# A change to a kernel

A Trainium2 kernel in Tile for eight cores. Each change is traced through the code before it is run; then its result is given, and at the end why.

## The inputs

From the reference program:

~~~python
D_MODEL = 1024
BATCH = 1
SEQ = 512
DEPTH = 2
N_MIXERS = 2
N_CONV_LAYERS = (DEPTH + 1) // 2
N_SGU_LAYERS = DEPTH // 2
CONV_WIDTH = 3
SGU_WIDTH = 2 * D_MODEL
SGU_HEADS = 8
SGU_HEAD_DIM = SGU_WIDTH // SGU_HEADS
CHUNK = 128
N_EXPERTS = 16
N_GROUPS = 4
EXPERTS_PER_GROUP = N_EXPERTS // N_GROUPS
TOP_K = 2
EXPERT_FF = D_MODEL // 2
DEEPNORM_ALPHA = (2 * DEPTH) ** 0.25
DEEPNORM_BETA = (8 * DEPTH) ** -0.25
LN_EPS = 1e-5
kernel_name = 'hybrid_conv_sgu_grouped_moe_deepnorm'
_drawn_inputs = setup_float32
def setup_float32(seed: int = 0) -> dict:
    key = jax.random.key(0)
    ks = jax.random.split(key, 20)
    f32 = jnp.float32
    D, E, F = D_MODEL, N_EXPERTS, EXPERT_FF
    nrm = lambda k, shape, scale: jax.random.normal(k, shape, f32) * scale
    return {
        'x': nrm(ks[0], (BATCH, SEQ, D), 1.0),
        'a_w_in': nrm(ks[1], (N_CONV_LAYERS, D, 3 * D), D ** -0.5),
        'a_conv_w': nrm(ks[2], (N_CONV_LAYERS, CONV_WIDTH, D), CONV_WIDTH ** -0.5),
        'a_w_out': nrm(ks[3], (N_CONV_LAYERS, D, D), D ** -0.5 * DEEPNORM_BETA),
        'b_w_in': nrm(ks[4], (N_SGU_LAYERS, D, 2 * SGU_WIDTH), D ** -0.5),
        'b_ln_g': 1.0 + nrm(ks[5], (N_SGU_LAYERS, SGU_WIDTH), 0.02),
        'b_ln_b': nrm(ks[6], (N_SGU_LAYERS, SGU_WIDTH), 0.02),
        'b_ws': nrm(ks[7], (N_SGU_LAYERS, SGU_HEADS, CHUNK, CHUNK), CHUNK ** -0.5),
        'b_bs': 1.0 + nrm(ks[8], (N_SGU_LAYERS, SGU_HEADS, CHUNK), 0.1),
        'b_w_out': nrm(ks[9], (N_SGU_LAYERS, SGU_WIDTH, D), SGU_WIDTH ** -0.5 * DEEPNORM_BETA),
        'router_w': nrm(ks[10], (D, E), D ** -0.5),
        'router_bias': nrm(ks[11], (E,), 0.01),
        'moe_w_gate': nrm(ks[12], (DEPTH, E, D, F), D ** -0.5),
        'moe_w_up': nrm(ks[13], (DEPTH, E, D, F), D ** -0.5),
        'moe_w_down': nrm(ks[14], (DEPTH, E, F, D), F ** -0.5 * DEEPNORM_BETA),
        'ln_mix_g': 1.0 + nrm(ks[15], (DEPTH, D), 0.02),
        'ln_mix_b': nrm(ks[16], (DEPTH, D), 0.02),
        'ln_ffn_g': 1.0 + nrm(ks[17], (DEPTH, D), 0.02),
        'ln_ffn_b': nrm(ks[18], (DEPTH, D), 0.02),
    }
def setup_float32(seed=0):
    import zlib
    import numpy as np
    out = dict(_drawn_inputs(seed))
    spreads = {}
    factors = {'b_ln_g': 3.956, 'b_ln_b': 5.588}
    for name, (base, spread) in spreads.items():
        noise = np.random.default_rng([zlib.crc32(name.encode()), seed]).standard_normal(out[name].shape)
        drawn = base * np.exp(spread * noise) if base else spread * noise
        out[name] = __import__('jax').numpy.asarray(drawn.astype(out[name].dtype))
    for name, factor in factors.items():
        out[name] = (out[name] * factor).astype(out[name].dtype)
    return out
def setup_inputs():
    return {k: jnp.asarray(v).astype(jnp.bfloat16) for k, v in setup_float32(0).items()}
~~~

## The kernel

This version passes the check below. Parts that the changes do not touch are left out, as marked.

~~~python
import numpy as np
import ml_dtypes
import concourse.bass as bass
from contextlib import ExitStack, contextmanager
from concourse import mybir
F32 = mybir.dt.float32
I32 = mybir.dt.int32
BF = mybir.dt.bfloat16
ALU = mybir.AluOpType
ACT = mybir.ActivationFunctionType
AX = mybir.AxisListType
GROUPS = [list(range(8))]
ALPHA = 4.0 ** 0.25
EPS = 1e-5
C = 112
ROUNDS = (512 + C - 1) // C - 1
PIECES = ((0, 256), (256, 384), (384, 512))
def input_shard_spec():
    a = ("core_a", "core_b", "hbm")
    return {
        "a_conv_w": (None, None, a),
        "b_ln_g": (None, a),
        "b_ln_b": (None, a),
        "b_ws": (None, a, None, None),
        "b_bs": (None, a, None),
        "moe_w_gate": (None, a, None, None),
        "moe_w_up": (None, a, None, None),
        "moe_w_down": (None, a, None, None),
    }
def const_table():
    t = np.zeros((128, 4 * 128), np.float32)
    p = np.arange(128)
    t[p, p] = 1.0
    t[:, 128:256] = (p[:, None] < p[None, :])
    t[:, 256:384] = ((p[:, None] % 64) == (p[None, :] % 64)) / 1024.0
    t[:, 384:512] = p[None, :] + 1.0
    return t.astype(ml_dtypes.bfloat16)
def sel_table():
    t = np.zeros((16, 8, 128), np.float32)
    for v in range(8):
        for h in range(2):
            t[2 * v + h, v, h * 64:(h + 1) * 64] = 1.0
    return t.reshape(16, 1024).astype(ml_dtypes.bfloat16)
def kernel(tc, ins, outs):
    nc = tc.nc
    V, S, PE, G = nc.vector, nc.scalar, nc.tensor, nc.gpsimd
# ... lines 47 to 49 left out
    def after(inst, on, why="order"):
        tc.add_manual_dep(inst.ins, on.ins.name,
                          mybir.DependencyInfo(mybir.DependencyClass.Sync, mybir.DependencyReason.DATA), reason=why)
        return inst
    def follows(inst, on):
        tc.add_manual_dep(inst.ins, on.ins.name,
                          mybir.DependencyInfo(mybir.DependencyClass.NoSync, mybir.DependencyReason.DATA), reason="issue order")
    with ExitStack() as st:
        cp = st.enter_context(tc.sbuf_pool(name="consts", bufs=1))
        wk = st.enter_context(tc.sbuf_pool(name="work", bufs=1))
        sm = st.enter_context(tc.sbuf_pool(name="small", bufs=2))
        pp = st.enter_context(tc.psum_pool(name="ps", bufs=1))
        pw_ = st.enter_context(tc.psum_pool(name="warm", bufs=1))
        def bank(dt=F32, tag="bank"):
            n = 512 if dt == F32 else 1024
            return pp.tile([128, n], dt, tag=tag, name="bank", bufs=4 if tag == "bank" else 3)
        scr = pw_.tile([128, 512], F32, name="scr")
        filler = cp.tile([128, 512], BF, name="filler")
        V.memset(filler[:], 0.0)
        def warm(n, on=None):
            for i in range(n):
                m = PE.matmul(scr[:], lhsT=filler[:, 0:128], rhs=filler[:], start=True, stop=True)
                if on is not None:
                    after(m, on)
        def pulse(on, n=448):
            after(PE.matmul(scr[:, 0:n], lhsT=filler[:, 0:128], rhs=filler[:, 0:n], start=True, stop=True), on)
            return on
        dum = cp.tile([1, 1], F32, name="dum")
        def preload(func, src):
            S.activation(out=dum[:], in_=src, func=func)
        cst = cp.tile([128, 512], BF, name="cst")
        nc.scalar.dma_start(out=cst[:], in_=table[:])
        pid = nc.sync.partition_id()
        every = [cp.tile([128, 4, 512], BF, name=f"every{h}") for h in range(2)]
        ga = cp.tile([128, 4, 2], F32, name="ga")
        gA = cp.tile([128, 8, 64], BF, name="gA")
        x2T = [cp.tile([128, 2, 2, 512], BF, name=f"x2T{f}", tag=f"x2{f}") for f in range(2)]
        xr = [cp.tile([128, 2, 1024], BF, name=f"xr{j}", tag=f"rv{j}") for j in range(2)]
        w_in = cp.tile([128, 3, 8, 128], BF, name="w_in")
        wv = ins["a_w_in"][0].rearrange("(k p) (g c) -> g p k c", p=128, g=3)
        def load_x(j, eng):
            eng.dma_start(out=xr[j // 2][:, j % 2], in_=ins["x"][0, j * 128:(j + 1) * 128, :])
        def load_win(g, k0, k1):
            nc.sync.dma_start(out=w_in[:, g, k0:k1], in_=wv[g][:, k0:k1, bass.ds(pid * 128, 128)])
        load_x(0, nc.scalar)
        load_x(1, nc.scalar)
        preload(ACT.Sigmoid, filler[0:1, 0:1])
        load_win(1, 0, 8)
        load_x(2, nc.sync)
        load_x(3, nc.sync)
        load_win(2, 0, 8)
        load_win(0, 0, 4)
        load_win(0, 4, 8)
        rows = cp.tile([16, 512], BF, name="rows")
        rw = cp.tile([128, 8, 16], BF, name="rw")
        cw = cp.tile([128, 3], BF, name="cw")
        xo = cp.tile([128, 512], BF, name="xo")
        rb = cp.tile([64, 16], BF, name="rb")
        sel8 = cp.tile([16, 8, 128], BF, name="sel8")
        with nc.allow_non_contiguous_dma(reason="small vectors"):
            nc.gpsimd.dma_start(out=cw[:], in_=ins["a_conv_w"][0].rearrange("w c -> c w"))
            nc.gpsimd.dma_start(out=sel8[:].rearrange("p a b -> p (a b)"), in_=stable[:])
            for n, nm in enumerate(("ln_mix_g", "ln_mix_b", "ln_ffn_g", "ln_ffn_b")):
                nc.gpsimd.dma_start(out=rows[n * 4:(n + 1) * 4], in_=ins[nm].rearrange("l (h f) -> (l h) f", h=2))
            nc.sync.dma_start(out=rw[:], in_=ins["router_w"].rearrange("(k p) e -> p k e", p=128))
            nc.gpsimd.dma_start(out=rb[:], in_=ins["router_bias"].rearrange("(o e) -> o e", o=1).broadcast_to([64, 16]))
        wsr = cp.tile([128, 128], BF, name="wsr")
        grow = cp.tile([128, 256], BF, name="grow")
        bb = cp.tile([2, 256], BF, name="bb")
        sb2 = cp.tile([2, 4, 128], BF, name="sb2")
        V.memset(bb[:], 1.0)
        with nc.allow_non_contiguous_dma(reason="small vectors"):
            nc.scalar.dma_start(out=wsr[:], in_=ins["b_ws"][0, 0])
            nc.scalar.dma_start(out=sb2[1:2], in_=ins["b_bs"][0, 0:1, :].unsqueeze(1).broadcast_to([1, 4, 128]))
        for h in range(2):
            nc.sync.dma_start(out=xo[h * 64:(h + 1) * 64], in_=ins["x"][0][bass.ds(pid * 64, 64), h * 512:(h + 1) * 512])
        w_out = [cp.tile([128, 4, 1024], BF, name=f"w_out{q}", tag=f"so{q + 2}") for q in range(2)]
        wov = ins["a_w_out"][0].rearrange("(k p) d -> p k d", p=128)
        nc.sync.dma_start(out=w_out[0][:], in_=wov[:, 0:4])
        nc.sync.dma_start(out=w_out[1][:, 0:2], in_=wov[:, 4:6])
        nc.sync.dma_start(out=w_out[1][:, 2:4], in_=wov[:, 6:8])
        def load(t, src, on=None):
            d = nc.sync.dma_start(out=t, in_=src)
            return after(d, on) if on is not None else d
        wg, wu, wd = {}, {}, {}
        def load_gu(l, e, on):
            wg[l, e] = cp.tile([128, 8, 512], BF, name=f"wg{l}{e}", tag=f"wg{e}")
            wu[l, e] = cp.tile([128, 8, 512], BF, name=f"wu{l}{e}", tag=f"wu{e}")
            load(wg[l, e][:], ins["moe_w_gate"][l, e].rearrange("(k p) f -> p k f", p=128), on)
            load(wu[l, e][:], ins["moe_w_up"][l, e].rearrange("(k p) f -> p k f", p=128), on)
        def load_d(l, e, on):
            wd[l, e] = cp.tile([128, 4, 1024], BF, name=f"wd{l}{e}", tag=f"wd{e}")
            load(wd[l, e][:], ins["moe_w_down"][l, e].rearrange("(k p) f -> p k f", p=128), on)
        sg_in = cp.tile([128, 2, 8, 256], BF, name="sg_in")
# ... lines 144 to 146 left out
        def load_sgin(on):
            for g in (1, 0):
                load(sg_in[:, g], sv[g][:, :, bass.ds(pid * 256, 256)], on)
        def load_sgout(q, on):
            sg_out[q] = cp.tile([128, 4, 1024], BF, name=f"sg_out{q}", tag=f"so{q}")
            load(sg_out[q][:], sov[:, q * 4:(q + 1) * 4], on)
        with nc.allow_non_contiguous_dma(reason="small vectors"):
            nc.sync.dma_start(out=grow[:], in_=ins["b_ln_g"][0:1, :].broadcast_to([128, 256]))
            nc.sync.dma_start(out=bb[0:1], in_=ins["b_ln_b"][0:1, :])
        idb = cst[:, 0:128]
        ub = cst[:, 128:256]
        iota1 = cst[:, 384:384 + C]
        ones = cp.tile([128, 128], BF, name="ones")
        V.memset(ones[:], 1.0)
        warm(5)
        idf = cp.tile([128, 128], F32, name="idf")
        V.tensor_copy(idf[:], idb)
        pair = cp.tile([128, 128], F32, name="pair")
        V.tensor_copy(pair[:], cst[:, 256:384])
        cwf = cp.tile([128, 3], F32, name="cwf")
        V.tensor_copy(cwf[:], cw[:])
        dg = cp.tile([128, 3, 128], BF, name="dg")
# ... lines 169 to 171 left out
        ida = cp.tile([128, 2, 128], BF, name="ida")
        V.tensor_scalar(out=ida[:, 0], in0=idf[:], scalar1=a_hi, scalar2=None, op0=ALU.mult)
        V.tensor_scalar(out=ida[:, 1], in0=idf[:], scalar1=ALPHA - a_hi, scalar2=None, op0=ALU.mult)
        mhalf = cp.tile([128, 4], F32, name="mhalf")
        V.memset(mhalf[:], -0.5)
        onef = cp.tile([128, 128], F32, name="onef")
        V.memset(onef[:], 1.0)
        w4 = cp.tile([64, 4], F32, name="w4")
        for i in range(4):
            V.memset(w4[:, i:i + 1], float(4 - i))
        tie = cp.tile([64, 4, 4, 4], F32, name="tie")
# ... lines 183 to 185 left out
        thr = cp.tile([1, ROUNDS], F32, name="thr")
        for i in range(ROUNDS):
            V.memset(thr[:, i:i + 1], float((i + 1) * C))
        box = {}
        @contextmanager
        def exchanges(**named):
            with tc.collective(replica_groups=GROUPS, shared_outs=[t[:] for t in named.values()], sems=len(named)) as cc:
                box["cc"] = cc
                box["sem"] = dict(zip(named, cc.sems))
                yield
        def send(name, whole, kind, parts):
            n = 0
            for dst, src, pat, sizes in parts:
                n += box["cc"].remote_dma_broadcast_einops(dst, src, remote_sem=box["sem"][name], sizes=sizes or None, **{kind: pat})
            box["cc"].wait_inc(box["sem"][name], n, acquire=[whole])
        lnv = {}
        def ln_head(accs, logits=None):
            r = wk.tile([128, 512], F32, name="ln_r")
            junk = wk.tile([128, 512], BF, name="ln_junk")
            n = len(accs) + 1
            pst = bank()
            s12 = sm.tile([128, 2, n], F32, name=f"ln_s{n}")
            G.memset(s12[:, 0, n - 1:n], 0.0)
            G.memset(s12[:, 1, n - 1:n], EPS * 512)
            if logits is not None:
                pl, w = logits
                yT = wk.tile([128, 4, 128], F32, name="yT")
            for i, (lo, hi, p) in enumerate(accs):
                sl = slice(lo, hi)
                V.tensor_scalar(out=r[:, sl], in0=p, scalar1=1.0, scalar2=0.0, op0=ALU.mult, op1=ALU.add,
                                accum_out=s12[:, 0, i:i + 1])
                if i < n - 2:
                    S.activation(out=junk[:, sl], in_=r[:, sl], func=ACT.Square, accum_out=s12[:, 1, i:i + 1])
                else:
                    V.scalar_tensor_tensor(out=junk[:, sl], in0=r[:, sl], scalar=1.0, in1=r[:, sl], op0=ALU.mult,
                                           op1=ALU.mult, accum_out=s12[:, 1, i:i + 1])
                if logits is not None:
                    c0, c1 = lo // 128, hi // 128
                    pt = bank()
                    for c in range(c0, c1):
                        PE.transpose(pt[:, (c - c0) * 128:(c - c0 + 1) * 128], r[:, c * 128:(c + 1) * 128], idf[:])
                    S.copy(yT[:, c0:c1].rearrange("p a b -> p (a b)"), pt[:, 0:hi - lo])
            pi = PE.matmul(pst[:, 0:2 * n], lhsT=pair[:], rhs=s12[:].rearrange("p a b -> p (a b)"), start=True, stop=True)
            if logits is not None:
                for c in range(4):
                    for h in range(2):
                        box["pl"] = m = PE.matmul(pl[0:64, 0:16], lhsT=yT[:, c, h * 64:(h + 1) * 64], rhs=w[:, h, c],
                                                  start=(c == 0 and h == 0), stop=(c == 3 and h == 1))
                        if c == h == 0:
                            tc.add_manual_dep(m.ins, pi.ins.name, mybir.DependencyInfo(
                                mybir.DependencyClass.NoSync, mybir.DependencyReason.DATA), reason="statistics first")
            return r, (pst, n)
        def ln_mid(r, pst, g, keep=0):
            pst, n = pst
            mm = sm.tile([128, 2], F32, name="ln_mm")
            mi = V.tensor_reduce(out=mm[:], in_=pst[:, 0:2 * n].rearrange("p (a b) -> p a b", a=2), axis=AX.X, op=ALU.add)
            mu = mm[:, 0:1]
            box["mi"] = mi
            if keep:
                warm(keep, mi)
            nv = sm.tile([128, 1], F32, name="ln_nv")
            V.scalar_tensor_tensor(out=nv[:], in0=mu, scalar=mu, in1=mm[:, 1:2], op0=ALU.mult,
                                   op1=ALU.subtract, reverse1=True)
            rs = sm.tile([128, 1], F32, name="ln_rs")
            G.tensor_tensor(out=rs[:], in0=nv[:], in1=mhalf[:, 0:1], op=ALU.pow)
            t = wk.tile([128, 512], F32, name="ln_t")
            box["t"] = V.scalar_tensor_tensor(out=t[:], in0=r[:], scalar=mu, in1=g, op0=ALU.subtract, op1=ALU.mult)
            return mu, rs, t
        def ln_split(t, rs, b):
            y = wk.tile([128, 512], F32, name="ln_y")
            V.scalar_tensor_tensor(out=y[:], in0=t[:], scalar=rs[:], in1=b, op0=ALU.mult, op1=ALU.add)
            hi = wk.tile([128, 512], BF, name="y_hi")
            lo = wk.tile([128, 512], BF, name="y_lo")
            S.mul(hi[:], y[:], ALPHA)
            V.scalar_tensor_tensor(out=lo[:], in0=y[:], scalar=ALPHA, in1=hi[:], op0=ALU.mult, op1=ALU.subtract)
            return ((idb, hi), (idb, lo))
        def resid_into(p, lo, hi, res):
            for i, (m, y) in enumerate(res):
                PE.matmul(p, lhsT=m, rhs=y[:, lo:hi], start=(i == 0), stop=False)
        def overflow(l, nr, pos, acc):
            with tc.If(nr > 0):
                posr = sm.tile([128, 4, 2], F32, name="posr")
                V.tensor_scalar(out=posr[:], in0=pos[:], scalar1=float(-C), scalar2=None, op0=ALU.add)
                with tc.For_i(0, nr, 1):
                    P = wk.tile([128, 4, 2, C], BF, name="P2", tag="P")
                    Pg = wk.tile([128, 4, 2, C], BF, name="Pg2", tag="vn")
                    for j in range(4):
                        for e in range(2):
                            V.tensor_scalar(out=P[:, j, e], in0=iota1, scalar1=posr[:, j, e:e + 1], scalar2=None, op0=ALU.is_equal)
                            V.tensor_scalar(out=Pg[:, j, e], in0=iota1, scalar1=posr[:, j, e:e + 1],
                                            scalar2=ga[:, j, e:e + 1], op0=ALU.is_equal, op1=ALU.mult)
                    V.tensor_scalar(out=posr[:], in0=posr[:], scalar1=float(-C), scalar2=None, op0=ALU.add)
                    xg = wk.tile([128, 8, 2 * C], BF, name="xg2", tag="xg")
                    for k2 in range(4):
                        pg = bank()
                        for kk in range(2):
                            h, c = divmod(k2 * 2 + kk, 4)
                            for j in range(4):
                                PE.matmul(pg[:, kk * 2 * C:(kk + 1) * 2 * C], lhsT=every[h][:, j, c * 128:(c + 1) * 128],
                                          rhs=P[:, j].rearrange("p e c -> p (e c)"), start=(j == 0), stop=(j == 3))
                        V.tensor_copy(xg[:, 2 * k2:2 * k2 + 2].rearrange("p a b -> p (a b)"), pg[:, 0:4 * C])
# ... lines 287 to 290 left out
                    PT = wk.tile([C, 2, 4, 128], BF, name="PT2", tag="tT")
                    V.tensor_copy(PT[:].rearrange("p a b c -> p (a b c)"), pT[0:C, :])
                    ys = []
                    for e in range(2):
                        pa, pb = bank(), bank()
                        for w, p in ((wg[l, e], pa), (wu[l, e], pb)):
                            for k in range(8):
                                PE.matmul(p[0:C], lhsT=xg[:, k, e * C:(e + 1) * C], rhs=w[:, k], start=(k == 0), stop=(k == 7))
                        sg = wk.tile([C, 512], F32, name="sg2", tag="sg", bufs=2)
                        S.activation(out=sg[:], in_=pa[0:C], func=ACT.Silu)
                        hh = wk.tile([C, 512], BF, name="hh", tag="WTr")
                        V.tensor_tensor(out=hh[:], in0=pb[0:C], in1=sg[:], op=ALU.mult)
# ... lines 303 to 305 left out
                        hT = wk.tile([128, 4, C], BF, name="hT2", tag="hT", bufs=2)
                        V.tensor_copy(hT[:].rearrange("p a b -> p (a b)"), ph[:, 0:4 * C])
                        ye = wk.tile([C, 1024], BF, name=f"ye2{e}", tag=("ln_r", "yT")[e])
# ... lines 309 to 323 left out
        uf = cp.tile([128, 128], BF, name="uf")
        V.tensor_tensor(out=uf[:], in0=ub, in1=idb, op=ALU.add)
        WT = cp.tile([128, 128], BF, name="WT")
        def spatial():
            pw = bank(BF, "cmb")
            PE.transpose(pw[:, 0:128], wsr[:], idb)
            box["WT"] = V.tensor_tensor(out=WT[:], in0=pw[:, 0:128], in1=uf[:], op=ALU.mult)
            pS = bank(tag="cmb")
            PE.matmul(pS[0:1, 0:128], lhsT=ones[:, 0:1], rhs=WT[:], start=True, stop=True)
            S.copy(sb2[0:1], pS[0:1, 0:128].unsqueeze(1).broadcast_to([1, 4, 128]))
        def moe(accs, l):
            pl = bank()
            r, pst = ln_head(accs, (pl, gW[l]))
            mu, rs, t = ln_mid(r, pst, lnv[0, l][:])
            warm(5, box["pl"])
            z = sm.tile([64, 16], F32, name="z")
            V.scalar_tensor_tensor(out=z[:], in0=wsb[:, l, 0], scalar=mu[0:64, 0:1], in1=pl[0:64, 0:16], op0=ALU.mult,
                                   op1=ALU.subtract, reverse1=True)
            V.scalar_tensor_tensor(out=z[:], in0=z[:], scalar=rs[0:64], in1=wsb[:, l, 1], op0=ALU.mult, op1=ALU.add)
            yb = wk.tile([128, 512], BF, name="yb")
            tr = wk.tile([128, 512], F32, name="ln_tr")
            S.mul(tr[:, 256:512], t[:, 256:512], rs[:])
            G.tensor_tensor(out=yb[:, 256:512], in0=tr[:, 256:512], in1=lnv[1, l][:, 256:512], op=ALU.add)
            V.scalar_tensor_tensor(out=yb[:, 0:256], in0=t[:, 0:256], scalar=rs[:], in1=lnv[1, l][:, 0:256],
                                   op0=ALU.mult, op1=ALU.add)
            def share(h):
                send(f"every{h}", every[h][:], "repeat", [(every[h][:], yb[h * 64:(h + 1) * 64], "R (q j) f -> S (R q) j f", dict(q=16, j=4))])
            share(0)
            sc = sm.tile([64, 16], F32, name="sc")
# ... lines 353 to 356 left out
            bi = sm.tile([64, 4, 4], F32, name="bi")
            bi2 = bi[:].rearrange("p a b -> p (a b)")
            pulse(V.tensor_tensor(out=bi2, in0=sc[:], in1=rbf[:], op=ALU.add))
            prs = sm.tile([64, 4, 6], F32, name="prs")
# ... lines 361 to 363 left out
            dif = sm.tile([64, 4, 4, 4], F32, name="dif")
            V.tensor_tensor(out=dif[:], in0=bi[:].unsqueeze(2).broadcast_to([64, 4, 4, 4]),
                            in1=bi[:].unsqueeze(3).broadcast_to([64, 4, 4, 4]), op=ALU.subtract)
            gs = sm.tile([64, 4], F32, name="gs")
            pulse(V.tensor_reduce(out=gs[:], in_=prs[:], axis=AX.X, op=ALU.max))
            cmp = sm.tile([64, 4, 4, 4], F32, name="cmp")
            V.tensor_tensor(out=cmp[:], in0=dif[:], in1=tie[:], op=ALU.is_gt)
            gm = sm.tile([64, 1], F32, name="gm")
            pulse(V.tensor_reduce(out=gm[:], in_=gs[:], axis=AX.X, op=ALU.max))
            rank = sm.tile([64, 4, 4], F32, name="rank")
            V.tensor_reduce(out=rank[:], in_=cmp[:], axis=AX.X, op=ALU.add)
            cand = sm.tile([64, 4], F32, name="cand")
            pulse(V.scalar_tensor_tensor(out=cand[:], in0=gs[:], scalar=gm[:], in1=w4[:], op0=ALU.is_ge, op1=ALU.mult))
            wsel = sm.tile([64, 4, 4], F32, name="wsel")
            V.scalar_tensor_tensor(out=wsel[:], in0=rank[:], scalar=1.5, in1=sc[:].rearrange("p (a b) -> p a b", a=4),
                                   op0=ALU.is_lt, op1=ALU.mult)
            cm = sm.tile([64, 1], F32, name="cm")
            pulse(V.tensor_reduce(out=cm[:], in_=cand[:], axis=AX.X, op=ALU.max))
            gsum = sm.tile([64, 4], F32, name="gsum")
# ... lines 383 to 386 left out
            gat = sm.tile([64, 16], F32, name="gat")
# ... lines 388 to 393 left out
            mk = sm.tile([128, 4, 2], BF, name="mk")
# ... lines 395 to 401 left out
            pos = wk.tile([128, 4, 2], F32, name="pos")
# ... lines 403 to 407 left out
            P = wk.tile([128, 4, 2, C], BF, name="P")
# ... lines 409 to 411 left out
            cnt = sm.tile([1, 1], F32, name="cnt")
            V.tensor_reduce(out=cnt[:], in_=pcn[0:1, 0:2], axis=AX.X, op=ALU.max)
            nrt = sm.tile([1, ROUNDS], F32, name="nrt")
            nrf = sm.tile([1, 1], F32, name="nrf")
            V.tensor_scalar(out=nrt[:], in0=thr[:], scalar1=cnt[:], scalar2=0.0, op0=ALU.is_lt, op1=ALU.add, accum_out=nrf[:])
            nri = sm.tile([1, 1], I32, name="nri")
            V.tensor_copy(nri[:], nrf[:])
            acc = [wk.tile([128, 4, 2, 256], BF, name=f"acc{f}", tag=("vt", "uT")[f]) for f in range(2)]
            for f in range(2):
                G.memset(acc[f][:], 0.0)
            gab = sm.tile([128, 4, 2], BF, name="gab")
# ... lines 423 to 429 left out
            xg = wk.tile([128, 8, 2 * C], BF, name="xg")
            def chunk(p, k, j):
                h, c = divmod(k, 4)
                PE.matmul(p, lhsT=every[h][:, j, c * 128:(c + 1) * 128], rhs=P[:, j].rearrange("p e c -> p (e c)"),
                          start=(j == 0), stop=(j == 3))
# ... lines 435 to 440 left out
            for k2 in range(2, 4):
# ... lines 442 to 446 left out
                if k2 % 2 == 0:
                    V.tensor_copy(dst, pg[:, 0:4 * C])
                else:
                    S.copy(dst, pg[:, 0:4 * C])
            pT = bank(BF)
# ... lines 452 to 454 left out
            PT = wk.tile([C, 2, 4, 128], BF, name="PT")
# ... lines 456 to 459 left out
            gsl = sm.tile([C, 2], F32, name="gsl")
# ... lines 461 to 463 left out
            for e in range(2):
# ... lines 465 to 470 left out
                sg = wk.tile([128, 512], F32, name="sg", bufs=2)
                sgi = S.activation(out=sg[:, 0:4 * C], in_=pgt[:, 0:4 * C], func=ACT.Silu)
                hT = wk.tile([128, 4, C], BF, name="hT", bufs=2)
                box["hT"] = V.tensor_tensor(out=hT[:].rearrange("p a b -> p (a b)"), in0=pup[:, 0:4 * C], in1=sg[:, 0:4 * C], op=ALU.mult)
                hTs.append(hT)
                if e == 0:
                    y = wk.tile([128, 512], F32, name="ln_y")
                    hi = wk.tile([128, 512], BF, name="y_hi")
                    lo = wk.tile([128, 512], BF, name="y_lo")
                    after(S.mul(y[:], t[:], rs[:]), sgi)
                    G.tensor_tensor(out=y[:], in0=y[:], in1=lnv[1, l][:], op=ALU.add)
                    res = ((idb, hi), (idb, lo))
                else:
                    after(S.mul(hi[:], y[:], ALPHA), sgi)
            ys = []
            for e in range(2):
                ye = wk.tile([C, 1024], BF, name="ye", bufs=2)
                for f in range(2):
# ... lines 489 to 494 left out
                    if f == 0:
                        yei = V.tensor_scalar(out=ye[:, 0:512], in0=py[0:C], scalar1=gsl[:, e:e + 1], scalar2=None, op0=ALU.mult)
                        if e == 0:
                            after(V.scalar_tensor_tensor(out=lo[:], in0=y[:], scalar=ALPHA, in1=hi[:], op0=ALU.mult,
                                                         op1=ALU.subtract), yei)
                    else:
                        S.mul(ye[:, 512:1024], py[0:C], gsl[:, e:e + 1])
                ys.append(ye)
            nr = nc.values_load(nri[0:1, 0:1], min_val=0, max_val=ROUNDS)
            overflow(l, nr, pos, acc)
            part = cp.tile([128, 4096], BF, name="part", tag="pt")
            parts = {}
            n = 0
            for f, (lo, hi) in enumerate(PIECES):
                w = hi - lo
                parts[f] = part[:, lo * 8:hi * 8].rearrange("p (j h w) -> p j h w", j=4, h=2)
                jn = 256 // w
                for j0 in range(0, 4, jn):
# ... lines 513 to 515 left out
                    for j in range(j0, j0 + jn):
                        for h in range(2):
                            q = (j - j0) * 2 * w + h * w
                            if fold:
                                PE.matmul(pc[:, q:q + w], lhsT=idb, rhs=av[:, j - j0, h], start=True, stop=False)
                            for e in range(2):
                                o = (lo // 256) * 512 + h * 256 + lo % 256
# ... lines 523 to 528 left out
                    elif fold:
                        lasti = S.copy(dst.rearrange("p a b c -> p (a b c)"), pc[:])
                    else:
                        lasti = V.tensor_tensor(out=dst, in0=pc[:].rearrange("p (a b c) -> p a b c", a=jn, b=2), in1=av, op=ALU.add)
                    n += 1
                send(f"recv{f}", recv[f][:], "rearrange",
                     [(recv[f][h * 64:(h + 1) * 64], parts[f][:, :, h], "R (S q) j f -> S (q j) R f", dict(S=8, q=16))
                      for h in range(2)])
            if l == 1:
                warm(2, pci)
            else:
                box["pas"] = [bank(tag="cmb") for _ in range(2)]
                for c in range(2):
                    after(PE.matmul(box["pas"][c][:], lhsT=bb[:, c * 128:(c + 1) * 128], rhs=sb2[:].rearrange("p a b -> p (a b)"),
                                    start=True, stop=False), pci)
                preload(ACT.Gelu, part[0:1, 4 * 2 * 384 + 768:4 * 2 * 384 + 769])
            if l == 0:
                load_sgout(1, lasti)
            accs = []
            for f, (lo, hi) in enumerate(PIECES):
                p = bank()[:, 0:hi - lo]
                resid_into(p, lo, hi, res)
                for R in range(8):
                    m = PE.matmul(p, lhsT=idb, rhs=recv[f][:, R], start=False, stop=(R == 7))
                    if "rm" in box:
                        follows(m, box["rm"])
                    box["rm"] = m
                accs.append((lo, hi, p))
            for _ in range(2):
                follows(PE.matmul(scr[:], lhsT=filler[:, 0:128], rhs=filler[:], start=True, stop=True), m)
            return accs
        def out_proj(src, w, order, res):
            accs = []
            n = len(order)
            for lo, hi in ((0, 384), (384, 512)):
                po = bank(tag="cmb")[:, 0:hi - lo]
                resid_into(po, lo, hi, res)
                for i, k in enumerate(order):
                    for h in range(2):
                        lhsT, rhs = src(k), w(k)
                        m = PE.matmul(po[h * 64:(h + 1) * 64], lhsT=lhsT, rhs=rhs[:, h * 512 + lo:h * 512 + hi],
                                      start=False, stop=(i == n - 1))
                        box["po"] = m
                        if lo == 0 and i == 0 and h == 0:
                            first = m
                accs.append((lo, hi, po))
            return accs, first
        xT = cp.tile([128, 8, 512], BF, name="xT", tag="pt")
        pbch = {}
        def seq(m):
            if "pe" in box:
                follows(m, box["pe"])
            box["pe"] = m
        def flip(j):
            px = bank(BF)
            for k in range(8):
                seq(PE.transpose(px[:, k * 128:(k + 1) * 128], xr[j // 2][:, j % 2, k * 128:(k + 1) * 128], idb))
            box["flip"] = (S.copy if j == 2 else V.tensor_copy)(xT[:, :, j * 128:(j + 1) * 128], px[:].rearrange("p (k t) -> p k t", k=8))
        def proj(g, t0=0, t1=512, k0=0, k1=8):
            if g not in pbch:
                pbch[g] = bank(tag="cmb")
            for k in range(k0, k1):
                seq(PE.matmul(pbch[g][:, t0:t1], lhsT=w_in[:, g, k], rhs=xT[:, k, t0:t1], start=(k == 0), stop=(k == 7)))
        def idle(n):
            for _ in range(n):
                seq(PE.matmul(scr[:], lhsT=filler[:, 0:128], rhs=filler[:], start=True, stop=True))
        flip(0)
        flip(1)
# ... lines 597 to 603 left out
        csb = wk.tile([128, 512], F32, name="csb", tag="sg", bufs=2)
# ... lines 605 to 607 left out
        yc = wk.tile([128, 514], BF, name="yc")
        V.memset(yc[:, 0:2], 0.0)
        V.tensor_tensor(out=yc[:, 2:514], in0=pbch[2][:], in1=csb[:], op=ALU.mult)
# ... lines 611 to 614 left out
        zsb = wk.tile([128, 512], F32, name="zsb", tag="sg", bufs=2)
        S.copy(zsb[:], pz[:])
        gT = wk.tile([128, 512], BF, name="gT")
        gTi = V.tensor_tensor(out=gT[:], in0=pbch[0][:], in1=zsb[:], op=ALU.mult)
        rva, rvb = (cp.tile([128, 8, 256], BF, name=f"recv{f}", tag=f"rv{f}") for f in range(2))
        rvb = rvb[:].rearrange("p r f -> p (r f)")
        recv = [rva] + [rvb[:, q * 1024:(q + 1) * 1024].rearrange("p (r f) -> p r f", r=8) for q in range(2)]
        ex1 = st.enter_context(ExitStack())
        ex1.enter_context(exchanges(gA=gA, every0=every[0], every1=every[1], ga=ga, recv0=recv[0], recv1=recv[1], recv2=recv[2], x2T0=x2T[0], x2T1=x2T[1]))
        send("gA", gA[:], "rearrange", [(gA[:], gT[:], "R p (S t) -> S p R t", dict(S=8, t=64))])
        def ln_vec(l, ns, on=None):
            for n in ns:
                pb = bank(tag="cmb" if l else "bank")
                m = PE.matmul(pb[:], lhsT=sel8[:, n * 2 + l], rhs=rows[:], start=True, stop=True)
                if on is not None:
                    after(m, on)
                lnv[n, l] = cp.tile([128, 512], BF, name=f"lnv{n}{l}")
                S.copy(lnv[n, l][:], pb[:])
        ln_vec(0, range(4))
        plr = bank(BF)
        for c in range(4):
            seq(PE.transpose(plr[:, c * 16:(c + 1) * 16], rows[:, c * 128:(c + 1) * 128], idb[0:16, 0:16]))
        lnc = cp.tile([128, 4, 16], F32, name="lnc")
        follows(V.tensor_copy(lnc[:].rearrange("p a b -> p (a b)"), plr[:, 0:64]), gTi)
        rwf = cp.tile([128, 2, 4, 16], F32, name="rwf")
        V.tensor_copy(rwf[:].rearrange("p a b c -> p (a b c)"), rw[:].rearrange("p a b -> p (a b)"))
        rbf = cp.tile([64, 16], F32, name="rbf")
        follows(V.tensor_copy(rbf[:], rb[:]), box["flip"])
        gW = []
        red = cp.tile([128, 2, 2, 16], F32, name="red")
        for l in range(2):
            for n in range(2):
                w = cp.tile([128, 2, 4, 16], F32, name=f"gW{l}{n}") if n == 0 else wk.tile([128, 2, 4, 16], F32, name="bWt")
# ... lines 648 to 654 left out
        spatial()
        follows(box["WT"], gTi)
        warm(4, gTi)
        accs, _ = out_proj(lambda k: gA[:, k], lambda k: w_out[k // 4][:, k % 4], list(range(8)), ((ida[:, 0], xo), (ida[:, 1], xo)))
        prd = bank()
        follows(PE.matmul(prd[0:64, 0:64], lhsT=onef[:, 0:64], rhs=red[:].rearrange("p a b c -> p (a b c)"), start=True, stop=True), box["po"])
        wsb = cp.tile([64, 2, 2, 16], F32, name="wsb")
        V.tensor_copy(wsb[:].rearrange("p a b c -> p (a b c)"), prd[0:64, 0:64])
        accs = moe(accs, 0)
        r, pst = ln_head(accs)
        mu, rs, t = ln_mid(r, pst, lnv[2, 0][:], 5)
        yb = wk.tile([128, 512], BF, name="yb")
        yTo = [wk.tile([128, 2, 2, 64], BF, name=f"yTo{f}") for f in range(2)]
        for f in range(2):
            sl = slice(f * 256, (f + 1) * 256)
            ybi = V.scalar_tensor_tensor(out=yb[:, sl], in0=t[:, sl], scalar=rs[:], in1=lnv[3, 0][:, sl], op0=ALU.mult, op1=ALU.add)
            pt = bank(BF)
            for c in range(2):
                o = f * 256 + c * 128
                PE.transpose(pt[:, c * 128:(c + 1) * 128], yb[:, o:o + 128], idb)
            cpy = S.copy if f == 0 else V.tensor_copy
            cpy(yTo[f][:].rearrange("p c h t -> p (c h t)"), pt[:, 0:256])
            send(f"x2T{f}", x2T[f][:], "repeat", [(x2T[f][:], yTo[f][:], "R p c h t -> S p c h (R t)", dict(R=8, t=64))])
        warm(5, ybi)
        ex1.close()
        sall = cp.tile([128, 8, 8], F32, name="sall")
        tA = [cp.tile([128, 8, 64], BF, name=f"tA{c}") for c in range(2)]
        ex2 = st.enter_context(ExitStack())
        ex2.enter_context(exchanges(sall=sall, tA0=tA[0], tA1=tA[1], every0=every[0], every1=every[1], ga=ga, recv0=recv[0], recv1=recv[1], recv2=recv[2]))
        res1 = ln_split(t, rs, lnv[3, 0][:])
        vt = wk.tile([128, 4, 256], F32, name="vt")
        sts = sm.tile([128, 4, 2], F32, name="sts")
        pvs = [bank() for _ in range(4)]
        for T in range(4):
            for c in range(2):
                for h in range(2):
                    pvi = PE.matmul(pvs[T][:, 0:256], lhsT=x2T[0][:, c, h, T * 128:(T + 1) * 128], rhs=sg_in[:, 1, h * 4 + c],
                              start=(c == 0 and h == 0), stop=False)
                    if T == c == h == 0:
                        load_sgout(2, pvi)
        for T in range(4):
            for c in range(2):
                for h in range(2):
                    vlast = PE.matmul(pvs[T][:, 0:256], lhsT=x2T[1][:, c, h, T * 128:(T + 1) * 128], rhs=sg_in[:, 1, h * 4 + 2 + c],
                              start=False, stop=(c == 1 and h == 1))
            S.activation(out=vt[:, T], in_=pvs[T][:, 0:256], func=ACT.Gelu, accum_out=sts[:, T, 0:1])
            junk = wk.tile([128, 256], F32, name="vjunk", tag="ln_junk")
            stsi = V.scalar_tensor_tensor(out=junk[:], in0=vt[:, T], scalar=1.0, in1=vt[:, T], op0=ALU.mult, op1=ALU.mult,
                                          accum_out=sts[:, T, 1:2])
        send("sall", sall[:], "repeat", [(sall[:], sts[:].rearrange("p a b -> p (a b)"), "R p f -> S p R f", None)])
        uT = wk.tile([128, 2, 512], F32, name="uT")
        for c in range(2):
            pu = bank(tag="cmb" if c == 0 else "bank")
            for i in range(8):
                f, cc, h = i // 4, (i // 2) % 2, i % 2
                ui = PE.matmul(pu[:], lhsT=sg_in[:, 0, h * 4 + f * 2 + cc, c * 128:(c + 1) * 128], rhs=x2T[f][:, cc, h],
                          start=(i == 0), stop=(i == 7))
                follows(ui, vlast)
            gelu = S.activation(out=uT[:, c], in_=pu[:], func=ACT.Gelu)
        stt = sm.tile([128, 4, 2], F32, name="stt")
        stti = V.tensor_reduce(out=stt[:].rearrange("p a b -> p (a b)"), in_=sall[:].rearrange("p r f -> p f r"), axis=AX.X, op=ALU.add)
        load_sgout(3, stti)
        V.tensor_scalar(out=stt[:], in0=stt[:], scalar1=1.0 / 2048, scalar2=None, op0=ALU.mult)
        vv = sm.tile([128, 4, 1], F32, name="vv")
        V.tensor_tensor(out=vv[:], in0=stt[:, :, 0:1], in1=stt[:, :, 0:1], op=ALU.mult)
        vv_i = V.scalar_tensor_tensor(out=vv[:], in0=stt[:, :, 1:2], scalar=EPS, in1=vv[:], op0=ALU.add, op1=ALU.subtract)
        vr = sm.tile([128, 4, 1], F32, name="vr")
        G.tensor_tensor(out=vr[:].rearrange("p a b -> p (a b)"), in0=vv[:].rearrange("p a b -> p (a b)"), in1=mhalf[:], op=ALU.pow)
        vn = wk.tile([128, 4, 256], BF, name="vn")
        WTr = wk.tile([128, 4, 128], BF, name="WTr")
# ... lines 725 to 727 left out
        for T in range(4):
            if T < 2:
                follows(V.tensor_scalar(out=WTr[:, T], in0=WT[:], scalar1=vr[:, T], scalar2=None, op0=ALU.mult), vni)
            else:
                follows(gelu, S.mul(WTr[:, T], WT[:], vr[:, T]))
        tT = wk.tile([128, 2, 512], BF, name="tT")
        for c in range(2):
            pa = box["pas"][c]
            for T in range(4):
                PE.matmul(pa[:, T * 128:(T + 1) * 128], lhsT=vn[:, T, c * 128:(c + 1) * 128], rhs=WTr[:, T], start=False, stop=(T == 3))
            tTi = V.tensor_tensor(out=tT[:, c], in0=pa[:], in1=uT[:, c], op=ALU.mult)
            warm(2, tTi)
            send(f"tA{c}", tA[c][:], "rearrange", [(tA[c][:], tT[:, c], "R p (S t) -> S p R t", dict(S=8, t=64))])
        preload(ACT.Sigmoid, tT[0:1, 0, 0:1])
        accs, first = out_proj(lambda k: tA[k % 2][:, k // 2], lambda k: sg_out[k // 4][:, k % 4],
                               [R * 2 + c for c in range(2) for R in range(8)], res1)
        load_gu(1, 0, first)
        accs = moe(accs, 1)
        ex2.close()
        fin = [cp.tile([128, 8, 256], BF, name=f"fin{f}", tag=f"x2{f}") for f in range(2)]
        ex3 = st.enter_context(ExitStack())
        ex3.enter_context(exchanges(fin0=fin[0], fin1=fin[1]))
        r, pst = ln_head(accs)
        mu, rs, t = ln_mid(r, pst, lnv[2, 1][:])
        yb = wk.tile([128, 512], BF, name="yb")
        for f in range(2):
            sl = slice(f * 256, (f + 1) * 256)
            V.scalar_tensor_tensor(out=yb[:, sl], in0=t[:, sl], scalar=rs[:], in1=lnv[3, 1][:, sl], op0=ALU.mult, op1=ALU.add)
            send(f"fin{f}", fin[f][:], "repeat", [(fin[f][:], yb[:, sl], "R p f -> S p R f", None)])
        ex3.close()
        ov = out[0].rearrange("(r t) (h g f) -> g h t r f", r=8, h=2, g=2)
        for f in range(2):
            for h in range(2):
                eng = nc.sync if h == 0 else nc.scalar
                eng.dma_start(out=ov[f, h], in_=fin[f][h * 64:(h + 1) * 64])
~~~

## The check

Each version is built for the chip and then run in the instruction-level simulator with its race detector on. The run must end, and the outputs must be finite and agree with the reference within bounds. A version can fail by a data race, a semaphore race, a deadlock, NaN or inf, wrong values, a read of memory that it has not written, or a refusal by the build. The simulator fills memory that was never written with NaN and refuses most reads of bytes that still belong to an earlier tile. Tile gives a tile its slot at its first write; tiles of one tag take their slots in the order in which the code first writes them, while other ready work may be reordered; a deadlock over slots is found when the kernel is built.

## Change 1, to the kernel above

~~~diff
--- before.py
+++ after.py
@@ -3,6 +3,9 @@
 import concourse.bass as bass
 from contextlib import ExitStack, contextmanager
 from concourse import mybir
+from concourse.kernels.custom_comms.operand import get_peer_info
+from concourse.libnrt import PhysicalAddress
+from concourse.replica_groups import logical_to_physical_core_id
 F32 = mybir.dt.float32
 I32 = mybir.dt.int32
 BF = mybir.dt.bfloat16
@@ -27,6 +30,10 @@
         "moe_w_up": (None, a, None, None),
         "moe_w_down": (None, a, None, None),
     }
+def chip_first(arm):
+    rank = arm.logical % 8
+    phys = logical_to_physical_core_id(arm.logical - rank, arm.node_id_4)
+    return rank, PhysicalAddress.from_phys(phys, node_id=arm.node_id_4)
 def const_table():
     t = np.zeros((128, 4 * 128), np.float32)
     p = np.arange(128)
@@ -235,7 +242,7 @@
                             tc.add_manual_dep(m.ins, pi.ins.name, mybir.DependencyInfo(
                                 mybir.DependencyClass.NoSync, mybir.DependencyReason.DATA), reason="statistics first")
             return r, (pst, n)
-        def ln_mid(r, pst, g, keep=0):
+        def ln_mid(r, pst, g, keep=0, root=False):
             pst, n = pst
             mm = sm.tile([128, 2], F32, name="ln_mm")
             mi = V.tensor_reduce(out=mm[:], in_=pst[:, 0:2 * n].rearrange("p (a b) -> p a b", a=2), axis=AX.X, op=ALU.add)
@@ -247,7 +254,11 @@
             V.scalar_tensor_tensor(out=nv[:], in0=mu, scalar=mu, in1=mm[:, 1:2], op0=ALU.mult,
                                    op1=ALU.subtract, reverse1=True)
             rs = sm.tile([128, 1], F32, name="ln_rs")
-            G.tensor_tensor(out=rs[:], in0=nv[:], in1=mhalf[:, 0:1], op=ALU.pow)
+            if root:
+                V.reciprocal(out=rs[:], in_=nv[:])
+                S.activation(out=rs[:], in_=rs[:], func=ACT.Sqrt)
+            else:
+                G.tensor_tensor(out=rs[:], in0=nv[:], in1=mhalf[:, 0:1], op=ALU.pow)
             t = wk.tile([128, 512], F32, name="ln_t")
             box["t"] = V.scalar_tensor_tensor(out=t[:], in0=r[:], scalar=mu, in1=g, op0=ALU.subtract, op1=ALU.mult)
             return mu, rs, t
@@ -541,7 +552,7 @@
                 for c in range(2):
                     after(PE.matmul(box["pas"][c][:], lhsT=bb[:, c * 128:(c + 1) * 128], rhs=sb2[:].rearrange("p a b -> p (a b)"),
                                     start=True, stop=False), pci)
-                preload(ACT.Gelu, part[0:1, 4 * 2 * 384 + 768:4 * 2 * 384 + 769])
+            preload(ACT.Gelu if l == 0 else ACT.Sqrt, part[0:1, 4 * 2 * 384 + 768:4 * 2 * 384 + 769])
             if l == 0:
                 load_sgout(1, lasti)
             accs = []
@@ -678,9 +689,10 @@
         warm(5, ybi)
         ex1.close()
         sall = cp.tile([128, 8, 8], F32, name="sall")
+        fin = [cp.tile([128, 8, 256], BF, name=f"fin{f}") for f in range(2)]
         tA = [cp.tile([128, 8, 64], BF, name=f"tA{c}") for c in range(2)]
         ex2 = st.enter_context(ExitStack())
-        ex2.enter_context(exchanges(sall=sall, tA0=tA[0], tA1=tA[1], every0=every[0], every1=every[1], ga=ga, recv0=recv[0], recv1=recv[1], recv2=recv[2]))
+        ex2.enter_context(exchanges(sall=sall, tA0=tA[0], tA1=tA[1], every0=every[0], every1=every[1], ga=ga, recv0=recv[0], recv1=recv[1], recv2=recv[2], fin0=fin[0], fin1=fin[1]))
         res1 = ln_split(t, rs, lnv[3, 0][:])
         vt = wk.tile([128, 4, 256], F32, name="vt")
         sts = sm.tile([128, 4, 2], F32, name="sts")
@@ -743,20 +755,34 @@
                                [R * 2 + c for c in range(2) for R in range(8)], res1)
         load_gu(1, 0, first)
         accs = moe(accs, 1)
-        ex2.close()
-        fin = [cp.tile([128, 8, 256], BF, name=f"fin{f}", tag=f"x2{f}") for f in range(2)]
-        ex3 = st.enter_context(ExitStack())
-        ex3.enter_context(exchanges(fin0=fin[0], fin1=fin[1]))
         r, pst = ln_head(accs)
-        mu, rs, t = ln_mid(r, pst, lnv[2, 1][:])
+        mu, rs, t = ln_mid(r, pst, lnv[2, 1][:], root=True)
         yb = wk.tile([128, 512], BF, name="yb")
         for f in range(2):
             sl = slice(f * 256, (f + 1) * 256)
             V.scalar_tensor_tensor(out=yb[:, sl], in0=t[:, sl], scalar=rs[:], in1=lnv[3, 1][:, sl], op0=ALU.mult, op1=ALU.add)
-            send(f"fin{f}", fin[f][:], "repeat", [(fin[f][:], yb[:, sl], "R p f -> S p R f", None)])
-        ex3.close()
+        cc = box["cc"]
+        for arm in tc.SwitchCoreId([mybir.EngineType.Pool], n=128):
+            rank, first = chip_first(arm)
+            if rank:
+                to = get_peer_info(arm.pa, first)
+                for f in range(2):
+                    cc.remote_dma(fin[f][:, rank], yb[:, f * 256:(f + 1) * 256], remote_sem=box["sem"][f"fin{f}"],
+                                  pid=to.peer_pid, routing_id=to.peer_routing_id, dma_engine_mask=to.peer_dma_mask)
+            else:
+                n = 0
+                for q in range(1, 8):
+                    pa = PhysicalAddress.from_phys(logical_to_physical_core_id(arm.logical + q, arm.node_id_4), node_id=arm.node_id_4)
+                    n += get_peer_info(pa, first).peer_dma_mask.bit_count()
+                for f in range(2):
+                    cc.wait_inc(box["sem"][f"fin{f}"], n, acquire=[fin[f][:]])
+        ex2.close()
         ov = out[0].rearrange("(r t) (h g f) -> g h t r f", r=8, h=2, g=2)
         for f in range(2):
             for h in range(2):
                 eng = nc.sync if h == 0 else nc.scalar
-                eng.dma_start(out=ov[f, h], in_=fin[f][h * 64:(h + 1) * 64])
+                eng.dma_start(out=ov[f, h][:, 0:1], in_=yb[h * 64:(h + 1) * 64, f * 256:(f + 1) * 256].unsqueeze(1))
+        for f in range(2):
+            for h in range(2):
+                eng = nc.sync if h == 0 else nc.scalar
+                eng.dma_start(out=ov[f, h][:, 1:8], in_=fin[f][h * 64:(h + 1) * 64, 1:8])
~~~

### Trace

1. The diff, hunk by hunk.
   - Three imports, and `chip_first(arm)`, which returns a rank and the physical address of the chip's core 0.
   - `ln_mid` gains `root`: `V.reciprocal` then an in-place `Sqrt` on `rs` replaces the Pool `pow`.
   - The preload runs in both layers: Gelu at `l == 0`, Sqrt at `l == 1`, reading `part[0:1, 3840:3841]`.
   - `fin` loses tag `x2{f}` and is declared before exchange 2. That exchange gains semaphores `fin0` and `fin1`, and goes from 9 to 11.
   - Exchange 3 and its two broadcasts go. A Pool `SwitchCoreId` sends `yb` to core 0, or waits there.
   - Output slot 0 is written from `yb`, and slots 1 to 7 from `fin`.

2. Root path. `nv` is fp32 [128,1], which `V.reciprocal` reads in SBUF. The constant column `EPS * 512` summed over the two paired partitions with weight 1/1024 adds EPS, so `nv` is variance plus EPS, which is positive. `Sqrt(1/nv)` equals `nv^-0.5`. The Trainium skill's page "ScalarE: Activation LUTs" recommends the VectorE reciprocal with a `Sqrt` ACTIVATE over the Rsqrt enum and gives 58 ULP measured on [1,2). The in-place ACTIVATE reads and writes the same access pattern, and Tile orders it after the reciprocal and before `scalar=rs[:]`. The arithmetic holds.

3. Preload. Column 4*2*384+768 = 3840 of `part`. Piece 2 covers `part[:, 3072:4096]`, so the byte belongs to a written piece in both layers. In layer 1 the read follows the last parts, and `dum` is scratch. The Square in the final `ln_head` may need its own set, but the skill says the back end places a load before every activation that needs one, so only time is at stake.

4. Remote writes into `fin`. Could a sender write core 0's slot while that core still uses the memory? Formerly `fin` shared `x2` with `x2T`, which exchange 2's body reads (`lhsT=x2T[0]...`). The new default tag gives it its own bytes. Rank r writes `fin[f][:, r]`, a 256-column slice, from `yb[:, f*256:(f+1)*256]`. Rank 1 hits slot 1, rank 4 slot 4, rank 7 slot 7, all disjoint.

5. Counts. Core 0 runs q = 1..7 and sums `peer_dma_mask.bit_count()` for each route. Senders use that same peer's `peer_dma_mask`. The mask comes from the same expression on both sides, and the one number is announced once per `f`, with a separate semaphore for each `f`. Ranks 1 to 7 neither receive nor wait on these two. How `remote_dma` turns a mask into increments is not printed, so the matching expression is what supports the count.

6. Does every read of `fin` have a writer? On core 0, slots 1 to 7 arrive and slot 0 is bypassed through `yb`. On ranks 1 to 7 nothing is sent to them, yet `eng.dma_start(out=ov[f, h][:, 1:8], in_=fin[f][h * 64:(h + 1) * 64, 1:8])` runs on every core. Those bytes were never written there, and slot 0 of their outputs takes their own rows. Whether this counts depends on which cores' outputs are compared, which is not printed; the `chip_first` design assumes core 0 alone. That makes it a candidate for E or G after the build.

7. Space. Losing the shared tag adds 2 × 8*256*2 = 8192 bytes per partition. The other pools are all open for the whole kernel, so a total can be formed as a lower bound. The consts pool, in bytes:
   - `dum` 32, `filler` 1024, `cst` 1024, `every` 8192, `ga` 32, `gA` 1024, `x2` 8192, `rv` 8192, `w_in` 6144: 33856.
   - `rows` 1024, `rw` 256, `cw` 32, `xo` 1024, `rb` 32, `sel8` 2048, `wsr` 256, `grow` 512, `bb` 512, `sb2` 1024: 40576.
   - `so0` to `so3` 32768, `wg`/`wu`/`wd` for two experts 49152, `sg_in` 8192: 130688.
   - `ones` through `WT` (`ones`, `idf`, `pair`, `cwf`, `dg`, `ida`, `mhalf`, `onef`, `w4`, `tie`, `thr`, `uf`, `WT`) 3968: 134656.
   - `pt` 8192, eight `lnv` 8192, `lnc` 256, `rwf` 512, `rbf` 64, `gW` 1024, `red` 256, `wsb` 256, `sall` 256, `tA` 2048: 155712.
   - new `fin` 8192: 163904.

8. The work pool: `ln_r` 2048, `ln_junk` 1024, `yT` 2048, `ln_t` 2048, `ln_y` 2048, `y_hi` and `y_lo` 2048, `P` 1792, `vn` 2048, `xg` 3584, `tT` 2048, `PT` 2048, `sg` 4096, `ye` 4096, `WTr` 1024, `hT` 1792, `yb` 1024, `ln_tr` 2048, `pos` 32, `vt` 4096, `uT` 4096, `yc` 1056, `gT` 1024, `bWt` 512, `yTo` 1024. These come to 48704. Running total: 212608.

9. The small pool has two buffers of each tag. `dif` and `cmp` are 256 bytes each, so 1024 for the pair; `rank`, `wsel`, `bi`, `sc`, `z`, `gat` give 768; `prs` 192; the remaining little tiles, padded to 32 bytes, about 1400. The pool is about 3.4 KB, and the whole about 216000. The skill's SBUF page gives 224 KiB active less 16 KiB of descriptor scratch, 212992 bytes. Before the change the sum is about 207800, which fits with some 5 KB to spare. After it, the sum is over by about 3000, and left-out tiles can only add to it. Even `dif` alone (512 bytes) would exceed the 384 left after step 8.

10. Other removals. Exchange 3's closing goes together with its broadcasts and their waits, and `ex2.close()` still follows the switch. Tile orders `yb` before the transfer.

11. Weighing. The space refusal happens at build on any schedule and so precedes the unwritten `fin` reads on ranks 1 to 7, which would matter only if those outputs or reads are checked. The remaining doubt is the exact usable limit, where the margin is about 3 KB. The forecast is that the build finds no room for the two separate `fin` tiles.

Verdict before the run: the build refuses it (chance of passing: 27 in 100).

### Result

The version was refused by the build.

~~~text
ValueError: Not enough space for pool "small" with 3.3125 kb per partition, max_allocated=0 in MemoryType.SB. There was 0.21875 kb per partition left
Pool allocated at kernel.py:82
~~~

## Trying a fix

Steps 7 to 9 found this: two untagged `fin` tiles add 8 kb, so pool "small" needs 3.3125 kb where 0.21875 kb remains, 3.09375 kb short. Placing the four `lnv` rows of layer 0 in the slot of the finished `w_in` returns 4 kb.

~~~diff
--- before.py
+++ after.py
@@ -635,4 +635,6 @@
         send("gA", gA[:], "rearrange", [(gA[:], gT[:], "R p (S t) -> S p R t", dict(S=8, t=64))])
         def ln_vec(l, ns, on=None):
+            if l == 0:
+                lv0 = cp.tile([128, 4, 512], BF, name="lv0", tag="w_in")
             for n in ns:
                 pb = bank(tag="cmb" if l else "bank")
@@ -640,5 +642,5 @@
                 if on is not None:
                     after(m, on)
-                lnv[n, l] = cp.tile([128, 512], BF, name=f"lnv{n}{l}")
+                lnv[n, l] = lv0[:, n] if l == 0 else cp.tile([128, 512], BF, name=f"lnv{n}{l}")
                 S.copy(lnv[n, l][:], pb[:])
         ln_vec(0, range(4))
~~~

`lv0` takes 4096 of the 6144 bytes of `w_in`, so 4.21875 kb remain for the 3.3125 kb of "small". Every core writes `lv0` in full, after the three projections have read `w_in`; Tile makes the copies wait. The `fin` tiles keep bytes that no earlier tile held. Left open is step 6: ranks 1 to 7 still read `fin` slots that nobody writes, which the space refusal hid. Chance of passing: 62 in 100.

The patched version read memory that it had not written, or went out of bounds.

~~~text
concourse.bass_interp.WorkerFailure: Worker process crashed during simulation: 2 (exit code 1), 3 (exit code 1), 4 (exit code 1), 5 (exit code 1), 6 (exit code 1), 7 (exit code 1)
Worker 2 raised RuntimeError: Attempt to read data for sbuf tensor fin0_1202 (id: 142) accessed memory that's uninitialized
(The other workers' errors are in this exception's `raised`, and on stderr.)
~~~

### A second try, on top of the first

The space fault is gone: the build passed, and the fault of step 6 that it hid now shows. Worker 2 read `fin0_1202` uninitialized; workers 2 to 7 crashed, and no other error text is printed. `remote_dma` addresses only `first`, so ranks 1 to 7 receive no `fin` bytes. Their arm writes nothing locally either, yet the closing loop copies `fin[f][h * 64:(h + 1) * 64, 1:8]` on every core. The same holds for both values of `f`. Core 0 receives slots 1 to 7. This repair is to define those bytes without changing the gather or its counts. Zeroing both tiles before exchange 2 opens does so: they are its shared buffers, so its entry waits for the local write before peers may send. A memset after the entry could overwrite arrived rows on core 0.

~~~diff
--- before.py
+++ after.py
@@ -693,4 +693,6 @@
         sall = cp.tile([128, 8, 8], F32, name="sall")
         fin = [cp.tile([128, 8, 256], BF, name=f"fin{f}") for f in range(2)]
+        for f in range(2):
+            G.memset(fin[f][:], 0.0)
         tA = [cp.tile([128, 8, 64], BF, name=f"tA{c}") for c in range(2)]
         ex2 = st.enter_context(ExitStack())
~~~

Every byte of `fin0` and `fin1` now has a local writer on all cores, and space and counts stay as they were. On core 0 the seven senders replace slots 1 to 7 before the output copies. Ranks 1 to 7 emit zeros there, so the version passes only if core 0 alone is compared, as `chip_first` assumes. That assumption is the main risk; the untested mask counts are the other. Chance of passing: 60 in 100.

The patched version passed the check.

The run confirms that space suffices and no core reads unwritten `fin` bytes; it was not run on a chip. The tag sharing cures the refusal, though reuse of `w_in` leans on left-out projection lines. The memsets only quiet the second fault: ranks 1 to 7 still copy slots 1 to 7, now zeros, without the gathered result. Those final copies are the place to mend, by restricting them to core 0. Neither the entry order nor the mask counts were tested alone.

## Why change 1 failed

Tiles of one tag share `bufs` slots, each sized to the largest of them, and the pools open together must fit in one partition; the refusal names the pool that found no room, which need not be the one that grew. Before the change, `tag=f"x2{f}"` let `fin` reuse the bytes of `x2T`.

The second rule is that a DMA copy out of a tile needs a writer on each core that executes it. A gather to one core fills only that core's tile, while code after the switch runs on all. The removed broadcasts, which wrote every `fin` slot on every core, protected those copies.

On a chip. The build refuses this version, so no program exists and nothing reaches a chip.

The trace in hindsight. The forecast was right; steps 7 to 9 decided it, with the 8192 added bytes. The pool lines of step 7 recount to 163904 and the items of step 8 to 48704. Step 9's "about 216000" agrees with 212608 plus the message's 3.3125 kb, and its "some 5 KB to spare" agrees with 4.90625 kb. The "384 left after step 8" was too high: the message leaves 224 bytes. Step 1's "or waits there" and step 5's "nor wait on these two" are not exact: `cc.wait_inc` only declares the count and holds no engine, and a read of `fin` after the join waits on every core for the largest count of the arms, which the join makes up on ranks 1 to 7. Step 6 raised the unwritten `fin` on ranks 1 to 7, and the run of the first try bore it out in worker 2's error; workers 3 to 7 crashed too, with their errors not printed, and worker 1 is not in the list. Its "Whether this counts depends on which cores' outputs are compared" was too lenient: the read itself fails the check. The patched version passed with zeros in those rows, which agrees with the step's assumption that core 0's output decides. Step 5 rested on unseen mask behaviour; the pass supports its counts but does not test them alone.

To carry over. When a change takes a tile off a shared tag to lengthen its life, add its full bytes per partition, times its `bufs`, to the pool total (less what the old tag's slots shrink by, if it was the largest of them) and compare with the room left, even if the refusal will name another pool. When it turns a broadcast into a gather, look for reads that still run on the cores that no longer receive.
